# A change to a kernel

A Trainium2 kernel in raw Bass. Each change is traced through the code before it is run; then its result is given, and at the end why.

## The inputs

From the reference program:

~~~python
D_MODEL = 1024
BATCH = 1
SEQ = 1024
DEPTH = 1
CHUNK = 64
GDN_HEADS = 4
GDN_DK = 128
GDN_DV = 128
GDN_QK = GDN_HEADS * GDN_DK
GDN_VW = GDN_HEADS * GDN_DV
CONV_K = 4
FX_HEADS = 8
FX_DH = 64
FX_W = FX_HEADS * FX_DH
Q_BLOCK = 128
PEER_HEADS = 8
PEER_NKEYS = 128
PEER_DKEY = 256
PEER_TOPK = 16
PEER_NEXPERTS = PEER_NKEYS * PEER_NKEYS
PEER_TOKEN_BLOCK = 128
DEEPNORM_ALPHA = (2.0 * DEPTH) ** 0.25
DEEPNORM_BETA = (8.0 * DEPTH) ** -0.25
IN_SIZES = (GDN_QK, GDN_QK, GDN_VW, GDN_VW, GDN_HEADS, GDN_HEADS, FX_W, FX_W, FX_W, FX_HEADS, D_MODEL, D_MODEL)
IN_WIDTH = sum(IN_SIZES)
IN_VALUE_SEGMENTS = (2, 8)
kernel_name = 'hybrid_gdn_fox_peer_deepnorm'
_drawn_inputs = setup_inputs
def setup_inputs(seed: int = 0) -> dict:
    key = jax.random.key(seed)
    ks = jax.random.split(key, 20)
    f32 = jnp.float32
    L = DEPTH
    beta = DEEPNORM_BETA
    col_scale = np.ones((IN_WIDTH,), np.float32)
    off = np.cumsum((0,) + IN_SIZES)
    for seg in IN_VALUE_SEGMENTS:
        col_scale[off[seg]:off[seg + 1]] = beta
    nrm = jax.random.normal
    x = nrm(ks[0], (BATCH, SEQ, D_MODEL), f32)
    w_in = nrm(ks[1], (L, D_MODEL, IN_WIDTH), f32) * (D_MODEL ** -0.5) * jnp.asarray(col_scale)
    gdn_conv_w = nrm(ks[2], (L, CONV_K, 2 * GDN_QK + GDN_VW), f32) * (CONV_K ** -0.5)
    gdn_a_log = jnp.log(jax.random.uniform(ks[3], (L, GDN_HEADS), f32, 1.0, 16.0))
    dt = jnp.exp(jax.random.uniform(ks[4], (L, GDN_HEADS), f32, math.log(1e-3), math.log(1e-1)))
    gdn_dt_bias = dt + jnp.log(-jnp.expm1(-dt))
    gdn_norm_w = 1.0 + 0.02 * nrm(ks[5], (L, GDN_DV), f32)
    fox_f_bias = 2.0 + 0.1 * nrm(ks[6], (L, FX_HEADS), f32)
    w_out_gdn = nrm(ks[7], (L, GDN_VW, D_MODEL), f32) * (GDN_VW ** -0.5) * beta
    w_out_fox = nrm(ks[8], (L, FX_W, D_MODEL), f32) * (FX_W ** -0.5) * beta
    w_o = nrm(ks[9], (L, D_MODEL, D_MODEL), f32) * (D_MODEL ** -0.5) * beta
    ln1_g = 1.0 + 0.02 * nrm(ks[10], (L, D_MODEL), f32)
    ln1_b = 0.02 * nrm(ks[11], (L, D_MODEL), f32)
    peer_wq = nrm(ks[12], (L, D_MODEL, PEER_HEADS * PEER_DKEY), f32) * (D_MODEL ** -0.5)
    peer_keys = nrm(ks[13], (L, PEER_HEADS, 2, PEER_NKEYS, PEER_DKEY // 2), f32) * ((PEER_DKEY // 2) ** -0.5)
    peer_u = nrm(ks[14], (L, PEER_NEXPERTS, D_MODEL), f32) * (D_MODEL ** -0.5)
    peer_v = nrm(ks[15], (L, PEER_NEXPERTS, D_MODEL), f32) * beta
    ln2_g = 1.0 + 0.02 * nrm(ks[16], (L, D_MODEL), f32)
    ln2_b = 0.02 * nrm(ks[17], (L, D_MODEL), f32)
    return {'x': x, 'w_in': w_in, 'gdn_conv_w': gdn_conv_w, 'gdn_a_log': gdn_a_log, 'gdn_dt_bias': gdn_dt_bias, 'gdn_norm_w': gdn_norm_w, 'fox_f_bias': fox_f_bias, 'w_out_gdn': w_out_gdn, 'w_out_fox': w_out_fox, 'w_o': w_o, 'ln1_g': ln1_g, 'ln1_b': ln1_b, 'peer_wq': peer_wq, 'peer_keys': peer_keys, 'peer_u': peer_u, 'peer_v': peer_v, 'ln2_g': ln2_g, 'ln2_b': ln2_b}
def setup_inputs(seed=0):
    import zlib
    import numpy as np
    out = dict(_drawn_inputs(seed))
    spreads = {}
    factors = {'gdn_norm_w': 4.391, 'fox_f_bias': 35.928, 'ln2_g': 8.16, 'ln2_b': 8.214}
    for name, (base, spread) in spreads.items():
        noise = np.random.default_rng([zlib.crc32(name.encode()), seed]).standard_normal(out[name].shape)
        drawn = base * np.exp(spread * noise) if base else spread * noise
        out[name] = __import__('jax').numpy.asarray(drawn.astype(out[name].dtype))
    for name, factor in factors.items():
        out[name] = (out[name] * factor).astype(out[name].dtype)
    return out
~~~

## The kernel

This version passes the check below. Parts that the changes do not touch are left out, as marked.

~~~python
import concourse.bass as bass
from concourse import mybir
from contextlib import ExitStack
F32 = mybir.dt.float32
U32 = mybir.dt.uint32
ALU = mybir.AluOpType
ACT = mybir.ActivationFunctionType
AX = mybir.AxisListType
D = 1024
SEQ = 1024
P = 128
KB = D // P
T = 256
NB = SEQ // T
TT = T // P
NT = SEQ // P
GH = 4
FH = 8
FD = 64
PH = 8
TOPK = 16
SEL = PH * TOPK
ALPHA = 2.0 ** 0.25
NEG = -3.0e38
ROWS = 96
BETA0, FOX0 = 32, 64
LEVELS = 6
MA = (FH // 2) * 2 * TT
# ... lines 29 to 34 stand in the diff
         [("prod", c)] + [v for l in range(LEVELS) for v in [("lev", LEVELS * c + l)] + ([("og", c - 1)] if c and l == 1 else [])]
         + [("wu", c), ("ws", c), ("o", c)]] + [("og", TT - 1)]
ATTEND = [("att", m) for m in range(MA + 1)] + [("ot", 0)]
MERGE = [("mix", i) for i in range(8)] + [("wo", i) for i in range(2 * TT)] + [("ln", tt) for tt in range(TT)]
CHOOSE = [u for i in range(PH) for u in (("top", 2 * i), ("top", 2 * i + 1), ("cand", i), ("sel", i))] + [("idx", 0)]
def order():
    early = [("sm", 0)] + [("conv", c) for c in range(13)] + [("rT", 0)]
    beside = [u for u in PROJECT if u not in early] + [u for m in range(MA + 1) for u in (("att", m), ("ato", m))]
    gates = [("lev", LEVELS * (TT - 1) + l) for l in range(1, LEVELS)] + [(kind, TT - 1) for kind in ("ws", "o", "og")]
    units = [(kind, 0, i) for kind, i in early]
    done = 0
    for n, (kind, i) in enumerate(DELTA):
        units.append((kind, 0, i))
        upto = (n + 1) * len(beside) // len(DELTA)
        here, done = beside[done:upto], upto
        if (kind, i) in gates:
            m = 2 * gates.index((kind, i))
            half = (len(here) + 1) // 2
            here = here[:half] + [("gt", m)] + here[half:] + [("gt", m + 1)]
        units += [(k, 0, j) for k, j in here]
    units += [(kind, 0, i) for kind, i in ATTEND[-1:] + MERGE]
    for b in range(NB):
        if b:
            units += [(kind, b, i) for kind, i in DELTA + ATTEND + MERGE]
        after = PROJECT if b + 1 < NB else []
        done = 0
        for n, (kind, i) in enumerate(CHOOSE):
            units.append((kind, b, i))
            upto = min(len(after), max(0, (n - 1) * len(after) // (len(CHOOSE) - 4)))
            units += [(k, b + 1, j) for k, j in after[done:upto]]
            done = max(done, upto)
        assert done == len(after)
    return units
UNITS = order()
SHARE = {"sm": 8.0, "conv": 3.5, "z": 5.0, "rT": 1.5, "fqk": 3.5, "fv": 5.0, "prod": 18.0, "lev": 5.0, "wu": 4.0,
         "ws": 3.0, "o": 4.0, "og": 8.0, "att": 4.0, "ot": 4.0, "mix": 9.0, "wo": 6.0, "ln": 9.0,
         "top": 3.5, "cand": 6.5, "sel": 6.5, "idx": 3.0}
def share(kind, b):
    return SHARE[kind] * (1.0 + 0.7 * b if kind == "att" else 1.0)
def pace():
    first = UNITS.index(("idx", 0, 0))
    last = UNITS.index(("idx", NB - 1, 0))
    alone = UNITS.index(("top", NB - 1, 0))
    total = sum(share(kind, b) for kind, b, i in UNITS[first + 1:alone])
    dots, toks = [0], [0]
    ready, run, lately = 0, 0.0, 0
    for n, (kind, b, i) in enumerate(UNITS):
        if kind == "sel":
            ready, lately = T * b + TOPK * i, 0
        if kind == "idx" and b:
            ready = T * (b + 1)
        if n == first + 1:
            ready, base = T, dots[-1]
        lately += 1
        if n <= first:
            want = max(0, ready - TOPK) + round(TOPK * lately / 7) if ready else 0
# ... lines 91 to 147 left out
def item_loads():
    count, value = {}, {}
    for b in range(NB):
        merge = [("mix", i) for i in range(8)] if b else [("gt", i) for i in range(8)] + [("mo", i) for i in range(8)]
        for name, n in PITEMS + merge + [("wo", 0), ("wo", 1)] + [("pq", n) for n in range(16)]:
            half, q, _ = home(name, n)
# ... lines 154 to 157 left out
def build(nc, x, xT, w_qkv, w_z, w_sm, w_fqk, w_fv, w_mix, w_out, w_pq, conv_w, bias96, alog96,
          norm_w, ln, eu, ev, out):
    ctx = ExitStack()
    with ctx:
# ... lines 162 to 185 left out
        alog_c = sb("alog_c", [ROWS, 1])
        fcarry = sb("fcarry", [P, 1])
        eps_l2 = sb("eps_l2", [P, 1])
        normB = sb("normB", [P, P])
        ln2B = sb("ln2B", [P, 2, D])
        iota16 = sb("iota16", [P, TOPK])
        wslot = sb("wslot", [P, 2, 4096])
        eidx = sb("eidx", [P, 2 * TT, PH, TOPK], U32)
        idxT = sb("idxT", [P, 2 * TT, P], U32)
        gate = sb("gate", [P, 2 * TT, PH, TOPK])
        ring = sb("ring", [P, NR, D])
        h_cur = sb("h_cur", [P, 3, D])
        dots = sb("dots", [P, 2, SEL])
        wgt = sb("wgt", [P, SEL])
        wide32 = sb("wide32", [P, 32 * P])
        pst, pmv = sb("pst", [P, 2, 6]), sb("pmv", [P, 2])
        arena = sb("arena", [P, ARENA])
        class Region:
            def __init__(self, at):
                self.at = at
            def take(self, *shape, rows=P):
                n = 1
                for s in shape:
                    n *= s
                v = arena[0:rows, self.at:self.at + n]
                self.at += n
                assert self.at <= ARENA, self.at
                if len(shape) == 2:
                    v = v.rearrange("p (a b) -> p a b", a=shape[0])
                if len(shape) == 3:
                    v = v.rearrange("p (a b c) -> p a b c", a=shape[0], b=shape[1])
                return v
        r = Region(0)
        oTg = r.take(GH, T)
        rowsT = r.take(TT, ROWS)
        fqS = r.take(4, T)
        after_fq = r.at
        qkvS = r.take(12, T)
        zs = r.take(TT, 512)
        after_z = r.at
        xTs_ = r.take(KB, T)
        after_x = r.at
        sm = [r.take(T, rows=ROWS) for _ in range(6)]
        onesr = r.take(T, rows=ROWS)
        r = Region(after_x)
        fkst_ = r.take(2, T)
        acc, diag = Region(r.at).take(2, T), r.take(4, P)
        fvs_ = [r.take(512), Region(r.at).take(512)]
        raw = r.take(2, T + 3)
        rows = r.take(T, rows=ROWS)
        after_rows = r.at
        h1T = r.take(KB, T)
# ... lines 238 to 246 stand in the diff
        assert r.at <= ARENA - 2 * GH * P
        r = Region(after_z)
        nr = Region(r.at).take(8, T)
        kd, kbT, vn, qg, egB, DT, DTs, vb = (r.take(GH, P) for _ in range(8))
        sq = Region(r.at).take(8, T)
        MT, QK = r.take(GH, P), r.take(GH, P)
        X, Tm = r.take(GH, P), r.take(GH, P)
        Pm = r.take(GH, P)
        MS = r.take(2, GH, P)
        kbg, u, wT = kbT, Tm, Pm
        o = r.take(GH, P)
        colS = r.take(ROWS)
        gd, egc, be, ss, rs4 = (r.take(GH) for _ in range(5))
        r = Region(max(r.at, ARENA - 2 * GH * P))
        gB, bB = r.take(GH, P), r.take(GH, P)
        r = Region(after_fq)
        Osb_ = r.take(TT, 512)
        kh_ = r.take(2, SEQ)
        vh_ = r.take(2, SEQ // P, P)
        cB_ = r.take(2, SEQ)
        sx_ = r.take(2, SEQ)
        pT_ = r.take(SEQ // P, P)
        cBd_ = r.take(TT, P)
        oTf_ = r.take(4, T)
        nm, rsum, rinv = (sb(n, [P, 2]) for n in ("nm", "rsum", "rinv"))
        xTm_ = Region(ARENA - KB * T).take(KB, T)
        xTs0, Osb0, oTf0 = (ring[:, 2 * k:2 * k + n, :] for k, n in ((0, 2), (1, 1), (2, 1)))
        xTs0 = xTs0.rearrange("p a (k t) -> p (a k) t", t=T)
        Osb0 = Osb0.rearrange("p a (k t) -> p (a k) t", t=512)
        oTf0 = oTf0.rearrange("p a (k t) -> p (a k) t", t=T)
        fkst0, kh0 = ring[:, 5, 0:512], ring[:, 5, 512:1024]
        fvs0_, cB0 = ring[:, 6, :], ring[:, 7, 0:512]
        vh0, sx0 = ring[:, 7, 512:1024], ring[:, 8, 0:512]
        pT0, cBd0 = ring[:, 8, 512:768], ring[:, 8, 768:1024]
        fkst0, kh0, cB0, sx0 = (v.rearrange("p (a b) -> p a b", a=2) for v in (fkst0, kh0, cB0, sx0))
        pT0, cBd0 = (v.rearrange("p (a b) -> p a b", a=2) for v in (pT0, cBd0))
        vh0 = vh0.rearrange("p (a b c) -> p a b c", a=2, b=TT)
        sg0 = ring[:, 9:13, :].rearrange("p a (i k t) -> p (a i) k t", i=2, k=2)
        GB = [(B[2], B[5])] * 5 + [(B[0], B[1])] * 3
        xTs, xTm = [xTs0] + [xTs_] * (NB - 1), [xTs0] + [xTm_] * (NB - 1)
        fkst = [fkst0] + [fkst_] * (NB - 1)
        fvs = [[fvs0_[:, 0:512], fvs0_[:, 512:1024]]] + [fvs_] * (NB - 1)
        Osb, kh, vh, cB = ([a] + [v] * (NB - 1) for a, v in ((Osb0, Osb_), (kh0, kh_), (vh0, vh_), (cB0, cB_)))
        sx, pT, cBd, oTf = ([a] + [v] * (NB - 1) for a, v in ((sx0, sx_), (pT0, pT_), (cBd0, cBd_), (oTf0, oTf_)))
        PN, PF = [BY] + [B[4:6]] * (NB - 1), [BY] + [B[2:4]] * (NB - 1)
        SB = [[BY[0:1], BY[0:1]]] + [[B[0:2], B[2:4]]] * (NB - 1)
        TB = [BY[1:2]] + [B[4:6]] * (NB - 1)
        assert r.at <= ARENA - KB * T
        r = Region(after_fq)
        mixT = r.take(KB, T)
        h1 = r.take(TT, D)
        assert r.at <= after_z
        ln1B = Region(after_x).take(2, D)
        r = Region(after_rows)
# ... lines 301 to 304 left out
        s_w = [sems(f"s_w{i}_", 4) for i in range(2)]
# ... lines 306 to 323 left out
        s_gx, s_gxe, s_sel, s_iT, s_ixT = (sem(n) for n in ("s_gx", "s_gxe", "s_sel", "s_iT", "s_ixT"))
# ... lines 325 to 328 left out
        def flat(v):
            return v.rearrange("p a b -> p (a b)")
# ... lines 331 to 338 left out
        def _(sp):
            for dst, src in ((cw[:, :, :], conv_w), (bias_c[:, :], bias96), (alog_c[:, :], alog96),
                             (normB[:, :], norm_w.to_broadcast([P, P]))):
                sp.dma_start(dst, src).then_inc(s_cst, 16)
            for k in range(2):
                sp.dma_start(ln2B[:, k, :], ln[2 + k:3 + k, :].to_broadcast([P, D])).then_inc(s_cst, 16)
# ... lines 345 to 349 left out
            def fetch(name, n):
                half, q, size = home(name, n)
                src = source(name, n)
                dst = weights(name, n) if name != "sm" else weights(name, n)[:, 0:KB * ROWS]
                sp.dma_start(dst.rearrange("p (k c) -> p k c", k=src.shape[1]), src).then_inc(s_w[half][q], 16)
# ... lines 355 to 378 left out
            def gates(tile):
                for dst, r0 in ((gB, 0), (bB, BETA0)):
                    for h in range(GH):
                        sp.dma_start(dst[:, h, :], d_rows[r0 + h:r0 + h + 1, tile * P:(tile + 1) * P]
                                     .to_broadcast([P, P])).then_inc(s_gb, 16)
# ... lines 384 to 412 left out
            def forget(b, i, j):
                W, row = T * (b + 1), FOX0 + 2 * i + j
                sp.dma_start(cB[b][:, j, 0:W], d_rows[row:row + 1, 0:W].to_broadcast([P, W])).then_inc(s_cb[j], 16)
# ... lines 416 to 439 left out
            def ot(b, i):
# ... lines 441 to 443 left out
                for k in range(2):
                    sp.dma_start(ln1B[:, k, :], ln[k:k + 1, :].to_broadcast([P, D])).then_inc(s_xn, 16)
# ... lines 446 to 486 left out
            work = {"sm": sm_, "conv": conv, "z": z, "fqk": fqk, "rT": rT, "prod": prod, "wu": wu, "att": att, "gt": gt,
                    "ot": ot, "mix": mix, "wo": wo, "ln": ln_, "top": top, "cand": cand_}
# ... lines 489 to 494 left out
        def _(pool):
# ... lines 496 to 502 left out
            pool.iota(iota16[:, :], [[1, TOPK]], base=0, channel_multiplier=0, allow_small_or_imprecise_dtypes=True)
# ... lines 504 to 532 left out
            def gather_u(k):
                n, c = divmod(k, SEL)
                if c % TOPK == 0:
                    pool.wait_ge(s_sel, PH * (n // TT) + c // TOPK + 1)
                place_free(UPOS[k])
                pool.indirect_dma_start(
                    out=ring[:, UPOS[k] % NR, :], out_offset=None, in_=eu,
                    in_offset=bass.IndirectOffsetOnAxis(
                        ap=eidx[:, n % (2 * TT), c // TOPK, c % TOPK:c % TOPK + 1], axis=0),
# ... lines 542 to 560 left out
        def _(act):
            act.wait_ge(s_const, 1)
            act.wait_ge(s_cst, 16 * 6)
            act.activation(alog_c[:, :], alog_c[:, :], ACT.Exp).then_inc(s_cst2, 1)
# ... lines 565 to 584 left out
            def sm_(b, i):
                act.wait_ge(s_smE, b + 1)
                act.activation(sm[2], sm[1], ACT.Exp, scale=-1.0)
                act.activation(sm[5], sm[0], ACT.Exp, scale=-1.0).then_inc(s_smX, 1)
# ... lines 589 to 651 left out
            def prod(b, c):
                n = TT * b + c
                if c == 0:
                    for k in range(4):
                        act.wait_ge(g["ssum"], 4 * b + k + 1)
                        act.activation(flat(nr[:, 2 * k:2 * k + 2, :]), B[k][:, :], ACT.Ln, bias=eps_l2[:, :])
                    act.drain()
                    act.activation(nr, nr, ACT.Exp, scale=-0.5).then_inc(g["norm"], 1)
# ... lines 660 to 663 left out
                act.activation(egB, gB, ACT.Exp)
                act.activation(DT, DT, ACT.Exp)
                act.activation(gd, gd, ACT.Exp)
                act.activation(egc, colS[:, 0:GH], ACT.Exp).then_inc(g["exps"], 1)
            def lev(b, cl):
                c, l = divmod(cl, LEVELS)
                n = TT * b + c
                if l == 0:
# ... lines 672 to 680 left out
                    act.activation(flat(Tm), B[1][:, :], ACT.Copy).then_inc(g["t0"], 1)
                act.wait_ge(g["lp"], n * LEVELS + l + 1)
                act.activation(flat(Pm), B[4][:, :], ACT.Copy).then_inc(g["lpe"], 1)
            def wu(b, c):
                act.wait_ge(g["wu"], TT * b + c + 1)
                act.activation(flat(wT), B[1][:, :], ACT.Copy).then_inc(g["wte"], 1)
            def o_(b, c):
                act.wait_ge(g["o"], TT * b + c + 1)
                act.activation(flat(o), B[4][:, :], ACT.Copy)
# ... lines 690 to 695 left out
                act.activation(rs4, ss, ACT.Exp, scale=-0.5).then_inc(g["rt"], 1)
# ... lines 697 to 701 left out
            def att(b, m):
                if m < MA:
                    r, w = m % 2, (TT * b + m % TT + 1) * P
                    act.wait_ge(s_sc[r], (MA // 2) * b + m // 2 + 1)
                    act.activation(sx[b][:, r, 0:w], sx[b][:, r, 0:w], ACT.Exp, bias=nm[:, r:r + 1],
                                   accum_out=rsum[:, r:r + 1]).then_inc(s_ex[r], 1)
                if m:
                    nk = TT * b + (m - 1) % TT + 1
                    act.wait_ge(s_T, MA * b + m)
                    act.wait_ge(s_O, MA * b + m - 1)
                    for k0 in range(0, nk, 4):
                        k1 = min(nk, k0 + 4)
                        last = act.activation(flat(pT[b][:, k0:k1, :]), TB[b][k0 // 4][:, 0:(k1 - k0) * P], ACT.Copy)
                    last.then_inc(s_Te, 1)
            def ot(b, i):
                for tt in range(TT):
                    act.wait_ge(s_OT, TT * b + tt + 1)
                    act.activation(oTf[b][:, :, tt * P:(tt + 1) * P],
                                   B[4 + tt % 2][:, :].rearrange("p (a b) -> p a b", a=4), ACT.Copy).then_inc(s_OTe, 1)
            def gt(b, m):
                i, k = divmod(m, 2)
                act.wait_ge((s_ga, s_gb2)[k][i % 2], i // 2 + 1)
                act.activation(sg0[:, i, k, :], GB[i][k][:, 0:T], ACT.Exp, scale=-1.0).then_inc((s_sga, s_sg)[k][i % 2], 1)
            def mix(b, i):
                if b == 0:
                    return
                j, done = i % 2, 4 * b + i // 2
                act.wait_ge(s_ga[j], done + 1)
                act.wait_ge(s_mix[j], done)
                act.activation(sg[:, j, 0, :], B[3 * j][:, 0:T], ACT.Sigmoid).then_inc(s_sga[j], 1)
                act.wait_ge(s_gb2[j], done + 1)
                act.activation(sg[:, j, 1, :], B[3 * j + 2][:, 0:T], ACT.Sigmoid).then_inc(s_sg[j], 1)
            def ln_(b, tt):
                act.wait_ge(s_var, TT * b + tt + 1)
                act.activation(mv[:, 1:2], mv[:, 1:2], ACT.Sqrt).then_inc(s_std, 1)
                act.wait_ge(s_hT, TT * b + tt + 1)
                for k in range(2):
                    last = act.activation(h1T[:, 4 * k:4 * k + 4, tt * P:(tt + 1) * P],
                                          B[2 * (tt % 2) + k][:, :].rearrange("p (a b) -> p a b", a=4), ACT.Copy)
                last.then_inc(s_hTe, 1)
            def queries(it):
                act.wait_ge(s_pq, it + 1)
                act.wait_ge(s_scr, it)
                act.activation(flat(qp), B[0][:, :], ACT.Copy).then_inc(s_pqe, 1)
            def scores(it):
                act.wait_ge(s_scr, it + 1)
                act.wait_ge(s_top, it)
                act.activation(sc.rearrange("p a b c -> p (a b c)"), B[1][:, :], ACT.Copy).then_inc(s_sce, 1)
            def top(b, n):
                i, j = divmod(n, 2)
                if n == 0:
                    queries(PH * b)
                    scores(PH * b)
                elif j == 0:
                    exps(PH * b + i - 1)
                elif i + 1 < PH:
# ... lines 758 to 764 stand in the diff
            def idx(b, i):
                exps(PH * (b + 1) - 1)
                act.wait_ge(s_iT, b + 1)
                if b >= 2:
                    act.wait_ge(s_vq, (P // 4) * TT * (b - 1))
                act.activation(idxT[:, TT * b % (2 * TT):TT * b % (2 * TT) + TT, :],
                               B[0][:, 0:TT * P].rearrange("p (a b) -> p a b", a=TT), ACT.Copy).then_inc(s_ixT, 1)
            work = {"sm": sm_, "conv": conv, "z": z, "rT": rT, "fqk": fqk, "fv": fv, "prod": prod, "lev": lev, "wu": wu,
                    "o": o_, "og": og_, "att": att, "ot": ot, "gt": gt, "mix": mix, "ln": ln_, "top": top, "cand": cand_,
                    "idx": idx}
            for s, (kind, b, i) in enumerate(UNITS):
                if kind in work:
                    work[kind](b, i)
                experts(s + 1)
            for s in range(len(UNITS) + 1, len(DOTS)):
                experts(s)
        @block.vector
        def _(dve):
            dve.wait_ge(s_const, 1)
            dve.wait_ge(s_cst, 16 * 6)
            dve.wait_ge(s_cst2, 1)
            dve.tensor_scalar(alog_c[:, :], alog_c[:, :], -1.0, None, ALU.mult)
            dve.drain()
            def top16(vals, v16, i16):
                dve.max(v16[:, 0:8], vals)
                dve.drain()
                dve.max_index(i16[:, 0:8].bitcast(U32), v16[:, 0:8], vals)
                dve.drain()
                dve.match_replace(vals, v16[:, 0:8], vals, NEG)
# ... lines 794 to 800 stand in the diff
                dve.drain()
                dve.bn_aggr(mean_var[:, 0:2], flat(stats[:, :, :]))
                dve.drain()
                return dve.tensor_scalar(mean_var[:, 1:2], mean_var[:, 1:2], 1e-5, None, ALU.add)
            def normed(v, gb, mean_var):
                dve.reciprocal(mean_var[:, 1:2], mean_var[:, 1:2])
                dve.drain()
                dve.tensor_scalar(v, v, mean_var[:, 0:1], mean_var[:, 1:2], ALU.subtract, ALU.mult)
                dve.drain()
                dve.tensor_tensor(v, v, gb[:, 0, :], ALU.mult)
                dve.drain()
                return dve.tensor_tensor(v, v, gb[:, 1, :], ALU.add)
            def experts(s):
                for n in range(NT):
                    y = h_cur[:, n % 3, :]
                    if s == SUMMED[n] + 2:
                        dve.wait_ge(s_ys, n + 1)
                        normed(y, ln2B, pmv).then_inc(s_y, 1)
                    if s == SUMMED[n] + 1:
                        dve.wait_ge(s_vq, (P // 4) * (n + 1))
                        for k in range(2):
                            last = dve.scalar_tensor_tensor(y[:, k * 512:(k + 1) * 512], y[:, k * 512:(k + 1) * 512],
                                                            ALPHA, BY[k][:, :], ALU.mult, ALU.add)
                        last.then_inc(s_yev, 1)
                        dve.drain()
                        moments(y, pst, pmv).then_inc(s_yv, 1)
                    if s == DOTTED[n] + 1:
                        dve.wait_ge(s_gel, n + 1)
                        dve.tensor_tensor(wgt[:, :], wgt[:, :], gate[:, n % (2 * TT), :, :].rearrange("p h k -> p (h k)"),
                                          ALU.mult).then_inc(s_wm, 1)
                for k in range(DOTS[s - 1], DOTS[s]):
                    n, c = divmod(k, SEL)
                    if c == 0:
                        dve.wait_ge(s_h[n % 3], 16 * (n // 3 + 1))
                        dve.wait_ge(s_gel, max(0, n - 1))
                    p = UPOS[k]
                    dve.wait_ge(s_row[p % NR], 16 * (p // NR + 1))
                    row = ring[:, p % NR, :]
                    dve.tensor_tensor_reduce(
                        out=row, in0=row, in1=h_cur[:, n % 3, :], scale=1.0, scalar=0.0,
                        op0=ALU.mult, op1=ALU.add, accum_out=dots[:, n % 2, c:c + 1]).then_inc(s_dot, 1)
            def sm_(b, i):
                dve.wait_ge(s_proj, projected(b, "sm", 0))
                dve.wait_ge(s_rowst, 16 * b)
                V, A, E, U, L, XS = sm
                dve.tensor_scalar(V, B[4][0:ROWS, 0:T], bias_c[:, :], None, ALU.add)
                dve.memset(onesr, 1.0)
                dve.drain()
                dve.scalar_tensor_tensor(A, V, -1.0, V, ALU.mult, ALU.max).then_inc(s_smE, 1)
                dve.wait_ge(s_smX, b + 1)
                dve.tensor_scalar(U, E, 1.0, None, ALU.add).then_inc(s_smU, 1)
                dve.drain()
                dve.tensor_scalar(A, U, -1.0, None, ALU.add)
                dve.drain()
                dve.tensor_scalar(rows, A, 0.0, None, ALU.is_equal)
                dve.drain()
                dve.tensor_scalar(A, A, 1e-30, None, ALU.max)
                dve.tensor_tensor(rows, rows, E, ALU.mult)
# ... lines 859 to 861 left out
                dve.tensor_tensor(A, A, E, ALU.mult)
                dve.drain()
                dve.wait_ge(s_smL, b + 1)
                dve.tensor_tensor(L, L, A, ALU.mult)
                dve.drain()
                dve.tensor_tensor(L, L, rows, ALU.add)
                dve.tensor_scalar(A, V, 0.0, None, ALU.max)
                dve.tensor_scalar(U, V, 0.0, None, ALU.min)
                dve.tensor_scalar(XS, XS, 1.0, None, ALU.add)
                dve.drain()
                dve.tensor_tensor(A, A, L, ALU.add)
                dve.tensor_tensor(U, U, L, ALU.subtract)
                dve.reciprocal(rows, XS)
                dve.drain()
                dve.tensor_scalar(A, A, alog_c[:, :], None, ALU.mult)
                dve.drain()
                for tt in range(TT):
                    s = slice(tt * P, (tt + 1) * P)
                    dve.tensor_tensor_scan(rows[0:GH, s], onesr[0:GH, s], A[0:GH, s], 0.0, ALU.mult, ALU.add)
                dve.tensor_tensor_scan(rows[FOX0:FOX0 + FH, :], onesr[FOX0:FOX0 + FH, :], U[FOX0:FOX0 + FH, :],
                                       fcarry[FOX0:FOX0 + FH, :], ALU.mult, ALU.add).then_inc(s_rows, 1)
                dve.drain()
                dve.tensor_copy(fcarry[FOX0:FOX0 + FH, :], rows[FOX0:FOX0 + FH, T - 1:T])
            def conv(b, c):
# ... lines 886 to 893 left out
                dve.tensor_scalar(aj, rj[:, 0:T], cw[:, c, 0:1], None, ALU.mult)
                for k in range(1, 4):
                    dve.drain()
                    last = dve.scalar_tensor_tensor(aj, rj[:, k:k + T], cw[:, c, k:k + 1], aj, ALU.mult, ALU.add)
# ... lines 898 to 900 left out
            def prod(b, c):
# ... lines 902 to 910 left out
                if c == 0:
                    dve.tensor_tensor(sq, qkvS[:, 0:8, :], qkvS[:, 0:8, :], ALU.mult).then_inc(g["sq"], 1)
# ... lines 913 to 915 left out
                for h in range(GH):
                    dve.tensor_scalar(DT[:, h, :], gB[:, h, :], colS[:, h:h + 1], 0.0, ALU.subtract, ALU.min)
                dve.tensor_tensor(gd, gB[:, :, P - 1], colS[:, 0:GH], ALU.subtract).then_inc(g["diff"], 1)
                if c == 0:
                    dve.wait_ge(g["norm"], b + 1)
                    dve.tensor_tensor(qkvS[:, 4:8, :], qkvS[:, 4:8, :], nr[:, 4:8, :], ALU.mult)
                    dve.scalar_tensor_tensor(qkvS[:, 0:4, :], qkvS[:, 0:4, :], P ** -0.5, nr[:, 0:4, :], ALU.mult, ALU.mult)
                    dve.drain()
                dve.tensor_tensor(kbT, qkvS[:, 4:8, part], bB, ALU.mult).then_inc(g["qk"], 1)
                dve.wait_ge(g["exps"], n + 1)
                dve.tensor_tensor(DT, DT, incl[:, None, :].to_broadcast([P, GH, P]), ALU.mult)
                dve.tensor_tensor(qg, qkvS[:, 0:4, part], egB, ALU.mult)
                dve.tensor_tensor(be, egc, colS[:, BETA0:BETA0 + GH], ALU.mult)
# ... lines 929 to 931 left out
                dve.tensor_tensor(DTs, DT, strict[:, None, :].to_broadcast([P, GH, P]), ALU.mult)
            def lev(b, cl):
# ... lines 934 to 936 left out
                if l == 0:
                    dve.wait_ge(g["prod"], n + 1)
                    dve.tensor_tensor(flat(MT), B[4][:, :], flat(DTs), ALU.mult)
                    dve.drain()
                    dve.tensor_tensor(X, MT, levmask[:, 0:1, :].to_broadcast([P, GH, P]), ALU.mult)
                    dve.drain()
                    dve.tensor_tensor(X, ident[:, None, :].to_broadcast([P, GH, P]), X, ALU.subtract).then_inc(g["x0"], 1)
                    for k in range(2):
                        dve.tensor_tensor(MS[:, k, :, :], MT, levmask[:, k + 1:k + 2, :].to_broadcast([P, GH, P]),
                                          ALU.mult).then_inc(g["ms"], 1)
                    dve.tensor_tensor(flat(QK), B[5][:, :], flat(DT), ALU.mult)
                    dve.wait_ge(g["scaled"], n + 1)
                    for h in range(GH):
                        last = dve.tensor_scalar(kbg[:, h, :], B[2][:, h * P:(h + 1) * P], be[:, h:h + 1], None, ALU.mult)
# ... lines 951 to 953 left out
                if l < LEVELS - 1:
                    dve.wait_ge(g["tp"], n * (LEVELS - 1) + l + 1)
                    dve.tensor_tensor(flat(Tm), flat(Tm), B[1][:, :], ALU.subtract).then_inc(g["tx"], 1)
                dve.wait_ge(g["lt"], n * LEVELS + l + 1)
                dve.tensor_tensor(flat(X), flat(X), B[0][:, :], ALU.subtract).then_inc(g["lx"], 1)
                if l + 2 < LEVELS:
                    dve.tensor_tensor(MS[:, l % 2, :, :], MT, levmask[:, l + 3:l + 4, :].to_broadcast([P, GH, P]),
                                      ALU.mult).then_inc(g["ms"], 1)
            def wu(b, c):
                dve.drain()
                dve.wait_ge(g["wu"], TT * b + c + 1)
                dve.tensor_copy(flat(u), B[2][:, :])
            def ws(b, c):
                dve.drain()
                dve.wait_ge(g["ws"], TT * b + c + 1)
                dve.tensor_tensor(flat(vn), flat(u), B[3][:, :], ALU.subtract).then_inc(g["vn"], 1)
            def o_(b, c):
                dve.wait_ge(g["o"], TT * b + c + 1)
                for h in range(GH):
                    last = dve.scalar_tensor_tensor(state[:, h, :], state[:, h, :], egB[:, h, P - 1:P],
                                                    B[5][:, h * P:(h + 1) * P], ALU.mult, ALU.add)
                last.then_inc(g["S"], 1)
            def og_(b, c):
# ... lines 977 to 979 left out
                for h in range(GH):
                    dve.scalar_tensor_tensor(o[:, h, :], o[:, h, :], rs4[:, h:h + 1], normB[:, :], ALU.mult, ALU.mult)
                dve.drain()
                dve.wait_ge(s_natev[c], 4 * b + 1)
                dve.tensor_tensor(flat(o), flat(o), zs[:, c, :], ALU.mult).then_inc(g["og"], 1)
            def att(b, m):
                if m == 0 and b:
                    dve.wait_ge(g["oT"], TT * (b + 1))
                if m < MA:
# ... lines 989 to 991 left out
                    if qt == 0:
                        dve.wait_ge(s_cb[j], 16 * (4 * b + i + 1))
                        dve.tensor_tensor(cBd[b], cB[b][:, j, b * T:(b + 1) * T].rearrange("p (a b) -> p a b", a=TT),
                                          negup[:, None, :].to_broadcast([P, TT, P]), ALU.add)
# ... lines 996 to 999 left out
                    for k0 in range(0, n_full, 512):
                        k1 = min(n_full, k0 + 512)
                        dve.tensor_tensor(sx[b][:, r, k0:k1], SB[b][r][k0 // 512][:, 0:k1 - k0], cB[b][:, j, k0:k1],
                                          ALU.subtract)
                    off = n_full % 512
                    dve.tensor_tensor(sx[b][:, r, n_full:n_full + P], SB[b][r][n_full // 512][:, off:off + P],
                                      cBd[b][:, qt, :], ALU.subtract)
                    dve.drain()
                    dve.tensor_reduce(nm[:, r:r + 1], sx[b][:, r, 0:nk * P], AX.X, ALU.max, negate=True).then_inc(s_sc[r], 1)
                if b:
                    ato(b, m)
            def ato(b, m):
                if m:
                    i, mm, r = (m - 1) // 4, (m - 1) % 4, (m - 1) % 2
                    j, qt = divmod(mm, TT)
                    dve.wait_ge(s_O, MA * b + m)
                    dve.reciprocal(rinv[:, r:r + 1], rsum[:, r:r + 1])
                    dve.drain()
                    dve.tensor_scalar(Osb[b][:, qt, i * P + FD * j:i * P + FD * (j + 1)], TB[b][0][:, 0:FD],
                                      rinv[:, r:r + 1], None, ALU.mult).then_inc(s_Oe, 1)
            def gated0(i):
                dve.wait_ge(s_sga[i % 2], i // 2 + 1)
                dve.wait_ge(s_sg[i % 2], i // 2 + 1)
                dve.tensor_scalar(sg0[:, i, :, :], sg0[:, i, :, :], 1.0, None, ALU.add)
                dve.drain()
                dve.reciprocal(sg0[:, i, :, :], sg0[:, i, :, :])
            def gt(b, m):
                i, k = divmod(m, 2)
                if k and i:
                    gated0(i - 1)
            def mix(b, i):
                j, done = i % 2, 4 * b + i // 2
                if b == 0 and i == 0:
                    gated0(7)
                gates = sg[:, j, :, :] if b else sg0[:, i, :, :]
                dve.drain()
                dve.wait_ge(s_sg[j], done + 1)
                dve.wait_ge(s_yb[j], done + 1)
                for k in range(2):
                    dve.tensor_tensor(mt[:, k, :], gates[:, k, :], B[3 * j + 1 - k][:, 0:T], ALU.mult)
                dve.drain()
                dve.tensor_tensor(mixT[:, i, :], mt[:, 0, :], mt[:, 1, :], ALU.add).then_inc(s_mix[j], 1)
            def wo(b, i):
                nh, tt = divmod(i, TT)
                if i == 0:
                    dve.wait_ge(s_xn, 48 * (b + 1))
                part = h1[:, tt, nh * 512:(nh + 1) * 512]
                dve.wait_ge(s_nat, 2 * TT * b + i + 1)
                dve.scalar_tensor_tensor(part, part, ALPHA, B[4 + tt][:, :], ALU.mult, ALU.add).then_inc(s_natev[tt], 1)
            def ln_(b, tt):
                dve.drain()
                moments(h1[:, tt, :], st, mv).then_inc(s_var, 1)
                dve.wait_ge(s_std, TT * b + tt + 1)
                normed(h1[:, tt, :], ln1B, mv).then_inc(s_h1, 1)
            def top(b, n):
                i, j = divmod(n, 2)
                if j == 0:
# ... lines 1057 to 1113 stand in the diff
            work = {"sm": sm_, "conv": conv, "prod": prod, "lev": lev, "wu": wu, "ws": ws, "o": o_, "og": og_, "att": att, "ato": ato,
                    "gt": gt, "mix": mix, "wo": wo, "ln": ln_, "top": top, "cand": cand_, "sel": sel, "idx": idx}
            for s, (kind, b, i) in enumerate(UNITS):
                if kind in work:
                    work[kind](b, i)
                experts(s + 1)
            for s in range(len(UNITS) + 1, len(DOTS)):
                experts(s)
        @block.tensor
        def _(pe):
            pe.wait_ge(s_const, 1)
            def experts(s):
                for n in range(NT):
                    if s == BEGUN[n]:
                        pe.wait_ge(s_wm, n + 1)
                        pe.wait_ge(s_yev, n)
                        pe.transpose(BY[0][:, 0:P], wgt[:, :], ident[:, :]).then_inc(s_wT, 1)
                        pe.wait_ge(s_w32, n + 1)
                for q in range(TOKS[s - 1] // 4, TOKS[s] // 4):
                    m = q % 32
                    for j in range(4):
                        p = VPOS[4 * q + j]
                        pe.wait_ge(s_row[p % NR], 16 * (p // NR + 1))
                    for k in range(2):
                        for j in range(4):
                            at = (32 * j + m) * 32
                            last = pe.matmul(BY[k][32 * j:32 * j + 32, :], wide32[:, at:at + 32],
                                             ring[:, VPOS[4 * q + j] % NR, k * 512:(k + 1) * 512],
                                             start=(m == 0), stop=(m == 31))
                    last.then_inc(s_vq, 1)
            def arrived(b, name, n):
                half, q, size = home(name, n)
                pe.wait_ge(s_w[half][q], 16 * LOADS[b, name, n])
            def block_mm(bank, w, rhs, nk=KB, k0=0):
                for k in range(nk):
                    last = pe.matmul(bank, w[:, k0 + k, :], rhs[:, k, :], start=(k == 0), stop=(k == nk - 1))
                return last
            def transpose4(bank, src):
                for h in range(4):
                    last = pe.transpose(bank[:, h * P:(h + 1) * P], src[:, h, :], ident[:, :])
                return last
            def heads(bank, lhs, rhs):
                for h in range(GH):
                    last = pe.matmul(bank[:, h * P:(h + 1) * P], lhs[:, h, :], rhs[:, h, :], start=True, stop=True)
                return last
            def item(name, n, k):
                return weights(name, n).rearrange("p (k c) -> p k c", k=k)
            def sm_(b, i):
                pe.wait_ge(s_xT, 16 * (b + 1))
                arrived(b, "sm", 0)
                for k in range(2):
                    pe.wait_ge(s_natev[k], 4 * b)
# ... lines 1166 to 1222 left out
            def prod(b, c):
# ... lines 1224 to 1235 left out
                if c == 0:
                    pe.wait_ge(g["sq"], b + 1)
                    pe.wait_ge(g["oT"], n)
                    for k in range(4):
                        pe.matmul(B[k][:, :], ones[:, :], flat(sq[:, 2 * k:2 * k + 2, :]), start=True, stop=True
# ... lines 1241 to 1250 left out
            def lev(b, cl):
                c, l = divmod(cl, LEVELS)
                n = TT * b + c
                if l == 0:
                    pe.wait_ge(g["x0"], n + 1)
                    transpose4(B[1], X).then_inc(g["t0p"], 1)
# ... lines 1257 to 1265 left out
                if l < LEVELS - 1:
                    heads(B[1], X, Pm).then_inc(g["tp"], 1)
                heads(B[0], Pm, X).then_inc(g["lt"], 1)
            def wu(b, c):
# ... lines 1270 to 1275 left out
                heads(B[1], kbg, X)
                heads(B[2], X, vb).then_inc(g["wu"], 1)
# ... lines 1278 to 1401 left out
            def scores(b, i):
                pe.wait_ge(s_pqe, PH * b + i + 1)
                pe.wait_ge(s_sce, PH * b + i)
                for j in range(2):
                    w = item("pq", 2 * i + j, 9)
                    for tt in range(TT):
                        at = (j * TT + tt) * P
                        last = pe.matmul(B[1][:, at:at + P], qp[:, j, tt * P:(tt + 1) * P], w[:, 8, :],
# ... lines 1410 to 1426 left out
            work = {"sm": sm_, "conv": conv, "z": z, "rT": rT, "fqk": fqk, "fv": fv, "prod": prod, "lev": lev, "wu": wu,
                    "ws": ws, "o": o_, "og": og_, "att": att, "ato": ato, "ot": ot, "gt": gt, "mix": mix, "wo": wo, "ln": ln_, "top": top,
                    "cand": cand_, "idx": idx}
# ... lines 1430 to 1482 left out
~~~

## The check

Each version is built for the chip and then run in the instruction-level simulator with its race detector on. The run must end, and the outputs must be finite and agree with the reference within bounds. A version can fail by a data race, a semaphore race, a deadlock, NaN or inf, wrong values, a read of memory that it has not written, or a refusal by the build. The simulator fills memory that was never written with NaN and refuses most reads of bytes that still belong to an earlier tile.

## Change 1, to the kernel above

~~~diff
--- before.py
+++ after.py
@@ -29,6 +29,7 @@
 ARENA = 16070
 NR = 15
 LAG = 8
+NCAND = 2 * TOPK // 2 + (TOPK - 1) * TOPK // 2
 PROJECT = ([("sm", 0)] + [("conv", c) for c in range(13)] + [("z", 0), ("z", 1), ("rT", 0)]
            + [("fqk", c) for c in range(8)] + [("fv", 0), ("fv", 1)])
 DELTA = [u for c in range(TT) for u in
@@ -238,9 +239,10 @@
         qp = r.take(2, T)
         sc = r.take(2, TT, P)
         tv, ti, tf = (r.take(2, TT, TOPK) for _ in range(3))
-        cand = Region(r.at).take(TT, 256)
-        eq = r.take(TT * TOPK, TOPK)
-        bv, bi, ba, bb, fa, fb = (r.take(TT, TOPK) for _ in range(6))
+        cand = r.take(TT, NCAND)
+        eq = Region(0).take(2 * TT * TOPK, TOPK)
+        bv, bi, bw = (r.take(TT, TOPK) for _ in range(3))
+        pos, fab = (r.take(2, TT, TOPK) for _ in range(2))
         eidf = r.take(TT, SEL)
         gsum = r.take(TT)
         st, mv = r.take(2, 6), r.take(2)
@@ -758,7 +760,7 @@
                     queries(PH * b + i + 1)
             def exps(it):
                 act.wait_ge(s_gx, it + 1)
-                act.activation(bv, bv, ACT.Exp).then_inc(s_gxe, 1)
+                act.activation(bw, bw, ACT.Exp).then_inc(s_gxe, 1)
             def cand_(b, i):
                 if i + 1 < PH:
                     scores(PH * b + i + 1)
@@ -794,7 +796,7 @@
                 dve.drain()
                 dve.max(v16[:, 8:16], vals)
                 dve.drain()
-                dve.max_index(i16[:, 8:16].bitcast(U32), v16[:, 8:16], vals)
+                return dve.max_index(i16[:, 8:16].bitcast(U32), v16[:, 8:16], vals)
             def moments(v, stats, mean_var):
                 for k in range(2):
                     dve.bn_stats(stats[:, k, :], v[:, k * 512:(k + 1) * 512])
@@ -1057,57 +1059,56 @@
                     dve.wait_ge(s_sce, PH * b + i + 1)
                 dve.drain()
                 for tt in range(TT):
-                    top16(sc[:, j, tt, :], tv[:, j, tt, :], ti[:, j, tt, :])
-                dve.drain()
-                last = dve.tensor_copy(tf[:, j, :, :], ti[:, j, :, :].bitcast(U32))
+                    last = top16(sc[:, j, tt, :], tv[:, j, tt, :], ti[:, j, tt, :])
                 if j == 1:
                     last.then_inc(s_top, 1)
             def gated(b, i):
                 e0 = TT * b % (2 * TT)
                 dve.wait_ge(s_gxe, PH * b + i + 1)
-                dve.tensor_reduce(gsum, bv, AX.X, ALU.add)
+                dve.tensor_reduce(gsum, bw, AX.X, ALU.add)
                 dve.drain()
                 dve.reciprocal(gsum, gsum)
                 dve.drain()
-                dve.tensor_tensor(gate[:, e0:e0 + TT, i, :], bv,
+                dve.tensor_tensor(gate[:, e0:e0 + TT, i, :], bw,
                                   gsum[:, :, None].to_broadcast([P, TT, TOPK]), ALU.mult)
                 dve.drain()
             def cand_(b, i):
                 dve.drain()
                 if i:
                     gated(b, i - 1)
+                tail = TOPK // 2
+                dve.tensor_copy(tf, ti.bitcast(U32))
                 for tt in range(TT):
-                    dve.tensor_tensor(cand[:, tt, :].rearrange("p (a b) -> p a b", a=TOPK),
-                                      tv[:, 0, tt, :, None].to_broadcast([P, TOPK, TOPK]),
-                                      tv[:, 1, tt, None, :].to_broadcast([P, TOPK, TOPK]), ALU.add)
+                    dve.tensor_scalar(cand[:, tt, 0:TOPK], tv[:, 1, tt, :], tv[:, 0, tt, 0:1], None, ALU.add)
+                    dve.tensor_tensor(cand[:, tt, TOPK:].rearrange("p (a b) -> p a b", b=tail),
+                                      tv[:, 0, tt, 1:, None].to_broadcast([P, TOPK - 1, tail]),
+                                      tv[:, 1, tt, None, 0:tail].to_broadcast([P, TOPK - 1, tail]), ALU.add)
                 dve.drain()
                 for tt in range(TT):
                     top16(cand[:, tt, :], bv[:, tt, :], bi[:, tt, :])
                 dve.drain()
-                dve.tensor_scalar(ba.bitcast(U32), bi.bitcast(U32), 4, None, ALU.logical_shift_right)
-                dve.tensor_scalar(bb.bitcast(U32), bi.bitcast(U32), 15, None, ALU.bitwise_and)
-                for tt in range(TT):
-                    dve.tensor_scalar(gsum[:, tt:tt + 1], bv[:, tt, 0:1], 1.0, None, ALU.mult)
-                dve.drain()
-                for tt in range(TT):
-                    last = dve.tensor_scalar(bv[:, tt, :], bv[:, tt, :], gsum[:, tt:tt + 1], None, ALU.subtract)
-                last.then_inc(s_gx, 1)
+                dve.tensor_tensor(bw, bv, bv[:, :, 0:1].to_broadcast([P, TT, TOPK]), ALU.subtract).then_inc(s_gx, 1)
+                dve.tensor_scalar(pos[:, 0, :, :].bitcast(U32), bi.bitcast(U32), 3, None, ALU.logical_shift_right)
+                dve.tensor_scalar(pos[:, 1, :, :].bitcast(U32), bi.bitcast(U32), 7, None, ALU.bitwise_and)
             def sel(b, i):
                 e0 = TT * b % (2 * TT)
-                for src, f, k in ((ba, fa, 0), (bb, fb, 1)):
-                    dve.tensor_copy(f, src.bitcast(U32))
-                    dve.drain()
-                    dve.tensor_tensor(eq, flat(f)[:, :, None].to_broadcast([P, TT * TOPK, TOPK]),
-                                      iota16[:, None, :].to_broadcast([P, TT * TOPK, TOPK]), ALU.is_equal)
-                    dve.drain()
-                    for tt in range(TT):
-                        e = eq[:, tt * TOPK:(tt + 1) * TOPK, :]
-                        dve.tensor_tensor(e, e, tf[:, k, tt, None, :].to_broadcast([P, TOPK, TOPK]), ALU.mult)
-                    dve.drain()
-                    dve.tensor_reduce(flat(f), eq, AX.X, ALU.add)
-                    dve.drain()
+                fa, fb, far = fab[:, 0, :, :], fab[:, 1, :, :], pos[:, 0, :, :]
+                dve.tensor_copy(fab, pos.bitcast(U32))
+                dve.drain()
+                dve.tensor_scalar(far, fa, 1.0, float(TOPK // 2), ALU.is_equal, ALU.mult)
+                dve.tensor_scalar(fa, fa, -1.0, 0.0, ALU.add, ALU.max)
+                dve.drain()
+                dve.tensor_tensor(fb, fb, far, ALU.add)
+                dve.drain()
+                dve.tensor_tensor(eq, fab.rearrange("p k t i -> p (k t i)")[:, :, None].to_broadcast([P, 2 * TT * TOPK, TOPK]),
+                                  iota16[:, None, :].to_broadcast([P, 2 * TT * TOPK, TOPK]), ALU.is_equal)
+                dve.drain()
+                hot = eq.rearrange("p (l a) i -> p l a i", a=TOPK)
+                dve.tensor_tensor(hot, hot, tf.rearrange("p k t i -> p (k t) i")[:, :, None, :].to_broadcast([P, 2 * TT, TOPK, TOPK]), ALU.mult)
+                dve.drain()
+                dve.tensor_reduce(fab.rearrange("p k t i -> p (k t i)"), eq, AX.X, ALU.add)
+                dve.drain()
                 dve.scalar_tensor_tensor(eidf[:, :, i * TOPK:(i + 1) * TOPK], fa, float(P), fb, ALU.mult, ALU.add)
-                dve.drain()
                 dve.scalar_tensor_tensor(eidx[:, e0:e0 + TT, i, :], fa, float(P), fb, ALU.mult, ALU.add).then_inc(s_sel, 1)
             def idx(b, i):
                 gated(b, PH - 1)
~~~

### Trace

1. The diff, hunk by hunk.
 - `NCAND` = 2*16//2 + 15*16//2 = 16 + 120 = 136.
 - Arena: `cand` becomes its own [2,136]. `eq` moves to arena offset 0 as [64,16]. `bv, bi, bw` are [2,16] each, `pos, fab` are [2,2,16] each, and `eidf`, `gsum`, `st`, `mv` move down.
 - ACT `exps` works on `bw` instead of `bv`, with semaphores `s_gx`/`s_gxe`.
 - `top16` returns its last `max_index`.
 - DVE `top` drops the drain and the copy to `tf`; `s_top` now sits on `max_index`.
 - `gated` reads `bw`.
 - `cand_` copies `tf`, builds 136 sums per `tt`, writes `bw` with `s_gx`, then writes `pos` by a shift and a mask.
 - `sel` decodes `pos` into `fab`, does one one-hot pass over `eq`, and writes `eidf` and `eidx` (`s_sel`) with no drain between them.

2. Are 136 candidates enough? With both lists sorted descending, pair (a,b) can be in the top 16 only if (a+1)(b+1) <= 16. For a = 0, b runs to 15, and `cand[:, tt, 0:TOPK]` holds those. For a >= 1, b <= 7, and the 15 x 8 block holds those. The flat order stays lexicographic, so ties resolve as before. The set is right.

3. Decode. Position 5: shift gives 0, mask 5, so (0,5). Position 12: shift 1, mask 4, `far` = 8, so a = max(0,0) = 0 and b = 12. Position 16: shift 2, so a = 1, b = 0. Position 135: shift 16, so a = 15, b = 7. All are correct.

4. Space and overlaps. The offsets are oTg 0..1024, rowsT to 1216, fqS to 2240, qkvS to 5312, zs to 6336, xTs to 8384. From 8384 the second region gives fkst to 8896, diag to 9408, fvs to 9920, raw to 10438, rows to 10694, h1T to 12742, qp to 13254, sc to 13766, and tv/ti/tf to 13958. The new part is cand to 14230, bv/bi/bw to 14326, pos/fab to 14454, eidf to 14710, gsum to 14712, st to 14724, mv to 14726. The limit is 16070 - 1024 = 15046, so it fits.

5. Does `eq` on 0..1024 hit live data? It covers exactly `oTg`. The units between MERGE(b) and DELTA(b+1) are CHOOSE and PROJECT, and by the buffer names PROJECT fills rowsT, fqS, qkvS and zs. The DVE waits on `s_yb` in `mix` and `s_nat` in `wo` before reaching `sel`, after PE's use of oTg. The next oTg write follows `g["og"]`, which comes from the DVE after `sel`. This closes, though the PE and ACT lines that touch oTg are left out.

6. `eidf` at 14454..14710 now overlaps `o` (14016..14528), `colS` (14528..14624) and the small columns to 14644. Those are written in DELTA(b+1), after `idx(b)`. ACT waits `s_iT` there, and PE runs in order. The colS writer's line is left out, so nothing is concluded against it.

7. `s_top`: the last `max_index` reads `sc[:, 1, 1, :]`. All earlier readers of `sc` precede it with drains inside `top16`, so ACT's overwrite in `scores` stays ordered. `tf` is copied in `cand_` after its opening `dve.drain()`, so `ti` has settled.

8. `bw`: the DVE writes it after a drain and increments `s_gx`. ACT waits `s_gx` >= it+1, then increments `s_gxe`, and `gated` waits for that before reading. The next write of `bw` comes after `gated(b, i-1)`, which ends with a drain. The handshake holds, and moving the `pos` work behind the increment does not disturb it.

9. Does `pos` settle before it is read? The writers are the last two instructions of `cand_`: `dve.tensor_scalar(pos[:, 0, :, :].bitcast(U32), ... logical_shift_right)` and `dve.tensor_scalar(pos[:, 1, :, :].bitcast(U32), ... bitwise_and)`. No drain follows them. The reader is the first instruction of `sel`: `dve.tensor_copy(fab, pos.bitcast(U32))`. No drain or wait precedes it in `sel`. In the old code `ba` and `bb` were followed by the `gsum` scalars and a `dve.drain()` before the subtraction, and that drain also covered `sel`'s first copy. The diff removed it.

10. Can something between the two units supply a drain? After `cand_` the loop calls `experts(s + 1)`, then the next unit. For b = 0, i = 0, `cand` is n = 2 in CHOOSE. len(PROJECT) = 1+13+2+1+8+2 = 27 and len(CHOOSE) = 33, so `upto` = (2-1)*27//29 = 0. No PROJECT unit lies between `cand(0,0)` and `sel(0,0)`. For b = 3 `after` is empty, so `cand` and `sel` are adjacent for all eight heads.

11. Can `experts` close it? Its dots are bare `tensor_tensor_reduce` instructions with waits on `s_row`, which DMAs increment, not the `pos` writers. Its only drains are in the `SUMMED` steps: 8 tokens' tiles, two steps each. At b = 0, i = 0 no selection has finished, since `gather_u` needs `s_sel` >= 1, which comes from `sel(0,0)` itself. So no dot or sum can stand there, and the mask write and the copy are consecutive DVE instructions.

12. Is adjacency enough? The Trainium skill's VectorE page says the pipeline flush between operations does not make a same-engine read-after-write safe. It describes a reader seeing a writer's tail stale when no semaphore lies between. One vector instruction (the mask) does separate the shift's write from the copy, but none separates the mask's write of `pos[:, 1]` from it. That half is unordered by anything in the code.

13. Remaining places. `tensor_scalar(far, fa, ...)` followed by `tensor_scalar(fa, fa, ...)` is a write after a read with no drain between; the copy out of `pos` was drained before `far` overwrote `pos[:, 0]`. `fb + far`, the one-hot, the product and the reduce each have a drain in front. `eidf` and `eidx` only share inputs, so the dropped drain there does no harm; `idx` passes through `gated`'s drains. `hot` has three free dims [4,16,16], which fits the 3-D patterns the skill gives for tensor-tensor. `to_broadcast` on `bv[:, :, 0:1]` expands a size-1 dim.

14. Weighing: selection arithmetic, space, the `eq` overlay and the `bw` handshake hold. The fault is the undrained read-after-write on `pos` from the end of `cand_` to the start of `sel`, present in the first block whatever the timing. The race detector should report it at the first `sel`, before any output is compared. The forecast is a data race.

Verdict before the run: it fails with a data race (chance of passing: 7 in 100).

### Result

The version failed with a data race.

~~~text
RaceCondition: Single-core race (core 0)
READ(arena) without proper synchronization with prior op WRITE(arena) which is DVE instruction #370, but this READ is only synchronized with DVE instructions through #368.
Prior Instruction I-11794 : DVE TensorScalarPtr out=[dt.uint32@arena_set+14326:[[16070, 128], [1, 32]]] in=[dt.uint32@arena_set+14262:[[16070, 128], [1, 32]], 3] op0=AluOpType.logical_shift_right reverse0=False op1=AluOpType.bypass reverse1=False apply_transpose=False is_tensor_scalar_addr=False is_scalar_tensor_tensor=False is_tensor_tensor_scan=False negate_second_output=False 
Current Instruction I-11796 : DVE TensorCopy out=[dt.float32@arena_set+14390:[[16070, 128], [1, 64]]] in=[dt.uint32@arena_set+14326:[[16070, 128], [1, 64]]] 
~~~

## Trying a fix

Step 9 found it: I-11794, DVE #370, shifts `bi` into `pos` at 14326, and I-11796 copies `pos` while synchronized only through #368. The mask between leaves `pos[:, 1]` equally open. A drain opening `sel` covers both writes, whatever `experts` issues between the units.

~~~diff
--- before.py
+++ after.py
@@ -1094,4 +1094,5 @@
                 e0 = TT * b % (2 * TT)
                 fa, fb, far = fab[:, 0, :, :], fab[:, 1, :, :], pos[:, 0, :, :]
+                dve.drain()
                 dve.tensor_copy(fab, pos.bitcast(U32))
                 dve.drain()
~~~

The drain stands between both `pos` writers and the copy in every `sel`. It changes no semaphore count, arena offset or value, and waits on no other engine. The remaining risk is what the first fault hid: the in-place write of `fa` after its read, the `eq` overlay on `oTg`, and `eidf` over `o` and `colS`, whose other accesses are partly left out. The PE waits likely order these last two, so a pass is expected. Chance of passing: 86 in 100.

The patched version passed the check.

The run confirms that the fault was the missing order on `pos`, and nothing it hid failed the check; the patched version was not run on a chip. The patch cures the fault and keeps every part of the change. The forecast's "likely order these" rests in part on left-out lines. The printed code shows no other place to mend.

## Why change 1 failed

The deciding rule comes from the message: a DVE read must be synchronized with the earlier DVE write, even on the same engine. The patched run shows that a drain between them is enough for the check. In the old kernel the `dve.drain()` ahead of the `bv` subtraction covered `ba` and `bb`.

On the chip the two halves differ. The Trainium skill's VectorE page says one intervening DVE op removes the measured stale read. The shift has the mask behind it. The mask has nothing behind it where `cand` and `sel` are adjacent, so stale values are possible there (inferred, not run).

The trace in hindsight. Steps 9 and 10 hold and decided it. Step 12 put its weight on the mask's half; the message names the shift's half, which the checker counts despite the instruction between. The start of `pos` in step 4 agrees with the message. Steps 5 and 6 rested partly on left-out lines. The patched version keeps the `eq` overlay on `oTg` and the new place of `eidf`, so the check raises nothing against either, and its outputs agree with the reference under the candidate set and the decode of steps 2 and 3.

To carry over. When a rewrite moves or merges DVE work and deletes a drain, then for read-after-write faults like this one list every later read that this drain covered, including the first read in the next unit's function, and check for a drain or semaphore between each write and that read.
